# A change to a kernel

A Trainium2 kernel in Tile for eight cores. Each change is traced through the code before it is run; then its result is given, and at the end why.

## The inputs

From the reference program:

~~~python
D_MODEL = 1024
BATCH = 1
SEQ = 256
DEPTH = 1
D_CONV = D_MODEL // 2
CONV_WIDTH = 31
N_RNN_HEADS = 4
RNN_HEAD_DIM = 128
D_RNN = N_RNN_HEADS * RNN_HEAD_DIM
RNN_CHUNK = 64
N_ATT_HEADS = 8
D_LATENT = 128
ATT_HEAD_DIM = 64
D_ATT = N_ATT_HEADS * ATT_HEAD_DIM
N_IDX_HEADS = 4
IDX_HEAD_DIM = 64
TOPK_MAX = 256
Q_BLOCK = 128
N_BUCKETS = 32
MAX_EXACT = N_BUCKETS // 2
MAX_DISTANCE = 128
N_EXPERTS = 32
TOPK_EXPERTS = 4
D_EXPERT = 256
D_SHARED = 256
ROUTE_SCALE = 2.5
MOE_BLOCK = 128
N_BRANCH = 3
DEEPNORM_ALPHA = (2 * DEPTH) ** 0.25
DEEPNORM_BETA = (8 * DEPTH) ** -0.25
LN_EPS = 1e-5
SPLITS = (2 * D_CONV,
          D_RNN, D_RNN, D_RNN, D_RNN,
          N_ATT_HEADS * D_LATENT, D_LATENT,
          N_IDX_HEADS * IDX_HEAD_DIM, IDX_HEAD_DIM, N_IDX_HEADS,
          N_BRANCH * D_MODEL)
N_IN = sum(SPLITS)
kernel_name = "hybrid_conv_hgrn2_dsa_moe_deepnorm"
~~~

The reference program's inputs, by name, type and shape, before any split over the cores:

~~~text
x: bfloat16 [1, 256, 1024]
ln_in_g: bfloat16 [1024]
ln_in_b: bfloat16 [1024]
w_in: bfloat16 [1, 1024, 7620]
b_in: bfloat16 [1, 7620]
conv_dw: bfloat16 [1, 31, 512]
conv_b: bfloat16 [1, 512]
conv_ln_g: bfloat16 [1, 512]
conv_ln_b: bfloat16 [1, 512]
w_conv_proj: bfloat16 [1, 512, 1024]
hgrn_gamma: bfloat16 [1, 512]
hgrn_norm_g: bfloat16 [1, 512]
w_rnn_proj: bfloat16 [1, 512, 1024]
kv_norm_g: bfloat16 [1, 128]
w_uv: bfloat16 [1, 8, 128, 64]
w_att_proj: bfloat16 [1, 512, 1024]
rel_bias: bfloat16 [32, 8]
w_out: bfloat16 [1, 1024, 1024]
ln_mix_g: bfloat16 [1, 1024]
ln_mix_b: bfloat16 [1, 1024]
router_w: bfloat16 [1, 1024, 32]
router_b: bfloat16 [1, 32]
w_expert_gu: bfloat16 [1, 32, 1024, 512]
w_expert_dn: bfloat16 [1, 32, 256, 1024]
w_shared_gu: bfloat16 [1, 1024, 512]
w_shared_dn: bfloat16 [1, 256, 1024]
ln_ffn_g: bfloat16 [1, 1024]
ln_ffn_b: bfloat16 [1, 1024]
~~~

## The kernel

This version passes the check below. Parts that the changes do not touch are left out, as marked.

~~~python
import contextlib
import math
import numpy as np
import concourse.bass as bass
from concourse import mybir
F32 = mybir.dt.float32
F16 = mybir.dt.float16
BF = mybir.dt.bfloat16
AL = mybir.AluOpType
AF = mybir.ActivationFunctionType
AX = mybir.AxisListType
EPS = 1e-5
ALPHA = 2.0 ** 0.25
NEG = -1e30
def input_shard_spec():
    ax = ("core_a", "core_b", "hbm")
    return {
        "x": (None, ax, None),
        "w_expert_gu": (None, ax, None, None),
        "w_expert_dn": (None, ax, None, None),
        "rel_bias": (None, ax),
    }
def _bucket(n):
    nf = np.maximum(n, 1).astype(np.float32)
    large = 16 + (np.log(nf / np.float32(16)) / np.float32(math.log(8.0)) * 16).astype(np.int32)
    return np.where(n < 16, n, np.minimum(large, 31))
def kernel(tc, ins, outs):
    nc = tc.nc
    out = outs[0]
    V, S_, P_, T_ = nc.vector, nc.scalar, nc.gpsimd, nc.tensor
# ... lines 31 to 34 left out
    GR = [list(range(8))]
    TAGS = dict(l1n="ln", l2n="ln", l3n="ln", l1sq="lsq", l2sq="lsq", l3sq="lsq", z1="z", z2="z", m1="fT", m2_="th", pe="gmx", qa="qa", ol="qa",
# ... lines 37 to 78 left out
    NC = 18
# ... lines 80 to 103 left out
    d_row = nc.dram_tensor("d_row", [512], BF)
    with tc.sbuf_pool(name="sb", bufs=1) as sb, tc.psum_pool(name="pp", bufs=8) as pp:
        def ps(dt=F32):
            return pp.tile([128, 512 if dt == F32 else 1024], dt, name="ps", tag="ps")
        def t(name, shape, dt=F32):
            return sb.tile(shape, dt, name=name, tag=TAGS.get(name, name))
# ... lines 110 to 112 left out
        def ld(out, in_):
            i = nc.sync.dma_start(out=out, in_=in_)
            if gate[0] is not None:
                tc.add_manual_dep(i.ins, gate[0].ins.name, dep, reason="load window")
            return i
# ... lines 118 to 127 left out
        def gbload(j, n, f=ld):
            v = ins[n] if len(ins[n].shape) == 1 else ins[n][0]
            f(out=gb[:, j], in_=v.rearrange("(q c) -> q c", q=4))
# ... lines 131 to 140 left out
        def wload(name, off, n):
            w = t(name, [128, 8, n], BF)
            ld(out=w[:], in_=w_in[:, :, bass.ds(off, n)])
            return w
        lp(out=P64[26:34], in_=ins["conv_b"][0].rearrange("(r c) -> r c", c=64))
        lp(out=P64[0:2], in_=ins["kv_norm_g"][0].rearrange("(r c) -> r c", c=64))
        wix = t("wix", [128, 8, 452], BF); ld(out=wix[:], in_=w_in[:, :, 4096:4548])
        wrm = t("wrm", [1, 2]); S_.activation(wrm[:], one32[:, 0:2], AF.Tanh)
        I16 = Cb1[:, 0:128].bitcast(F16)
        rep = Cb1[0:4, 128:256]
# ... lines 151 to 163 left out
        def loads_1():
            wcv = t("wcv", [128, 8, 128], BF)
            ld(out=wcv[:, :, 0:64], in_=w_in[:, :, bass.ds(64 * pid, 64)])
            ld(out=wcv[:, :, 64:128], in_=w_in[:, :, bass.ds(512 + 64 * pid, 64)])
            waq = wload("waq", 3072 + 128 * pid, 128)
            return wcv, waq
        def loads_2():
            oth = 256 * pih + 64 - 64 * pid
            wvg = t("wvg", [128, 8, 192], BF)
            ld(out=wvg[:, :, 0:64], in_=w_in[:, :, bass.ds(2048 + 64 * pid, 64)])
            ld(out=wvg[:, :, 64:128], in_=w_in[:, :, bass.ds(2048 + oth, 64)])
            ld(out=wvg[:, :, 128:192], in_=w_in[:, :, bass.ds(2560 + 64 * pid, 64)])
            wuv = t("wuv", [128, 64], BF)
            ld(out=wuv[:], in_=ins["w_uv"][0, bass.ds(pid, 1)].rearrange("o p v -> (o p) v"))
            ld(out=Cb2[:], in_=d_cb2[:, :])
            return wvg, wuv
        def loads_3():
            wat = t("wat", [64, 8, 128], BF)
            ld(out=wat[:], in_=ins["w_att_proj"][0].rearrange("(r p) n -> p r n", p=64)[:, :, bass.ds(128 * pid, 128)])
            wo = t("wo", [128, 1024], BF)
            ld(out=wo[:], in_=ins["w_out"][0, bass.ds(128 * pid, 128), :])
            wr = t("wr", [128, 8, 32], BF)
            ld(out=wr[:], in_=ins["router_w"][0].rearrange("(k p) n -> p k n", p=128))
            rbb = t("rbb", [32, 32], BF)
            ld(out=rbb[:], in_=ins["router_b"][0:1, :].broadcast_to([32, 32]))
            return wat, wo, wr, rbb
# ... lines 190 to 193 left out
        def load_gu(e, js=(0, 1)):
            v = ins["w_expert_gu"][0, e].rearrange("(k p) n -> p k n", p=128)
            for j in js:
                ld(out=wgu[:, e, 4 * j:4 * j + 4], in_=v[:, 4 * j:4 * j + 4])
        def load_dn(e):
            ld(out=wdn[:, e], in_=ins["w_expert_dn"][0, e].rearrange("(k p) n -> p k n", p=128))
        def load_sh():
            v = ins["w_shared_gu"][0].rearrange("(k p) n -> p k n", p=128)
            ld(out=wsg[:, :, 0:32], in_=v[:, :, bass.ds(32 * pid, 32)])
            ld(out=wsg[:, :, 32:64], in_=v[:, :, bass.ds(256 + 32 * pid, 32)])
            ld(out=wsd[:], in_=ins["w_shared_dn"][0, bass.ds(32 * pid, 32), :])
# ... lines 205 to 216 left out
        part = sb.tile([128, 2, 2, 1024], F16, name="part", tag="part")
        mpart = sb.tile([128, 2, 1024], F16, name="mpart", tag="mpart")
# ... lines 219 to 222 left out
        with tc.collective(replica_groups=GR, shared_outs=[hTh[:], hTl[:], pk1[:], pkc[:], mkT[:], cst[:], crT[:], atT[:], zr[:], h2T[:], grv[:], fin[:], cnr[:]], sems=18) as cc:
            def ag(dst, src, pat, k):
                return cc.remote_dma_broadcast_einops(dst, src, remote_sem=cc.sems[k], repeat=pat)
            gbs = t("gbs", [128, 6, 256])
            def gbcast(j, keep=False):
                q = ps()
                for h in range(2):
                    T_.matmul(q[:, 256 * h:256 * h + 256], lhsT=rep, rhs=gb[:, 2 * j + h], start=True, stop=True)
                if keep:
                    return q[:].rearrange("p (a b) -> p a b", a=2)
                S_.copy(gbs[:, 2 * j:2 * j + 2].rearrange("p a b -> p (a b)"), q[:])
            def warm(n):
                q = ps()
                for _ in range(n):
                    T_.matmul(q[:, 0:256], lhsT=wz[:, 0:128], rhs=wz[:], start=True, stop=True)
            lnp = [None]
            def lnorm(x, j, nm, dst, ssum=None, gbp=None):
                st = t(nm + "st", [128, 3]); m2 = t(nm + "m2", [128, 4])
                if ssum is None:
                    V.tensor_reduce(out=st[:, 0:1], in_=x, axis=AX.X, op=AL.add)
                else:
                    st = ssum
                sqj = t(nm + "sq", [128, 256])
                if j:
                    P_.tensor_scalar(out=st[:, 2:3], in0=st[:, 0:1], scalar1=-1.0, scalar2=None, op0=AL.mult)
                V.scalar_tensor_tensor(out=sqj[:], in0=x, scalar=1.0, in1=x, op0=AL.mult, op1=AL.mult, accum_out=st[:, 1:2])
                if not j:
                    V.tensor_scalar(out=st[:, 2:3], in0=st[:, 0:1], scalar1=-1.0, scalar2=None, op0=AL.mult)
# ... lines 251 to 256 left out
                else:
                    gbp = gbs[:, 2 * j:2 * j + 2]
                V.tensor_scalar(out=m2[:, 2:3], in0=q[:, 0:1], scalar1=q[:, 2:3], scalar2=q[:, 1:2], op0=AL.mult, op1=AL.add)
                lnp[0] = P_.tensor_tensor(out=m2[:, 3:4], in0=m2[:, 2:3], in1=c_half[:, 0:1], op=AL.pow)
                n = t(nm + "n", [128, 256])
                V.scalar_tensor_tensor(out=n[:], in0=x, scalar=q[:, 0:1], in1=gbp[:, 0], op0=AL.subtract, op1=AL.mult)
                for d in dst:
                    V.scalar_tensor_tensor(out=d, in0=n[:], scalar=m2[:, 3:4], in1=gbp[:, 1], op0=AL.mult, op1=AL.add)
            sp_ = [None]
            def split(src, hi, lo):
                sp_[0] = S_.copy(hi, src)
                return V.tensor_tensor(out=lo, in0=src, in1=hi, op=AL.subtract)
# ... lines 269 to 284 left out
            with tc.manual_schedule(engines={mybir.EngineType.PE}):
# ... lines 286 to 289 left out
                with tc.issue_after(lnp[0].ins):
                    U = t("U", [128, 288], F16); P_.memset(U[:], 0.0)
                    PT = t("PT", [128, 3, 128]); P_.memset(PT[:], 0.0)
                    I32 = t("I32", [128, 128]); P_.tensor_copy(I32[:], I16)
                    MQ = [t(f"MQ{l}", [128, 128 >> l, 2], F16 if l > 2 else F32) for l in range(7)]
                    MK = [t(f"MK{l}", [128, 128 >> l, 2], F16 if l > 2 else F32) for l in range(7)]
# ... lines 296 to 300 left out
                def own(x, k):
                    return x[:, 32 * k:32 * k + 32]
                def hv(k, lo=False):
                    return (hTl if lo else hTh)[:, :, 32 * k:32 * k + 32]
                def projT(w, both=False):
                    q = ps()
                    xs = (False, True) if both else (False,)
                    n = 0
                    for lo in xs:
                        for k in range(8):
                            T_.matmul(q[:, 0:256], lhsT=w(k), rhs=hv(k, lo), start=(n == 0), stop=(n == 8 * len(xs) - 1)); n += 1
                    return q
# ... lines 313 to 315 left out
                def idx(o, c0, c1):
                    n = 0
                    for x in (hoh, hol):
                        for k in range(8):
                            T_.matmul(o, lhsT=wix[:, k, c0:c1], rhs=own(x, k), start=(n == 0), stop=(n == 15)); n += 1
# ... lines 321 to 325 left out
                for x in (hoh, hol):
                    for k in range(8):
                        T_.matmul(pk[0:68, 0:32], lhsT=wix[:, k, 384:452], rhs=own(x, k), start=(n == 0), stop=(n == 15)); n += 1
                bch = t("bch", [128, NC]); V.tensor_scalar(out=bch[:], in0=bcf[:], scalar1=0.5, scalar2=None, op0=AL.mult)
                k1 = t("k1", [128, 2, 32], F16); ck = t("ck", [128, 2, 32], F16)
                kif = t("kif", [128, 32])
                for o_ in (0, 64):
                    V.tensor_scalar(out=kif[o_:o_ + 64], in0=pk[0:64, 0:32], scalar1=bcf[0:64, 10:11], scalar2=None, op0=AL.add)
                V.tensor_copy(k1[:, 0], kif[:])
                k1i = V.tensor_tensor(out=k1[:, 1], in0=kif[:], in1=k1[:, 0], op=AL.subtract)
# ... lines 336 to 338 left out
                idx(pq[:, 32:64], 256, 384)
                with tc.issue_after(k1i.ins):
                    qif = t("qif", [64, 4, 32]); qi2 = t("qi2", [128, 128], F16)
                    for h in range(4):
                        r = slice(64 * (h % 2), 64 * (h % 2) + 64)
                        qfi = V.tensor_scalar(out=qif[:, h], in0=pq[r, 32 * (h // 2):32 * (h // 2) + 32], scalar1=bcf[r, 8 + h // 2:9 + h // 2], scalar2=None, op0=AL.add)
                        if h == 0:
                            gate[0] = qfi
# ... lines 347 to 350 left out
                for hf in range(2):
                    T_.matmul(q[64 * hf:64 * hf + 64, 0:16], lhsT=dws[:, hf], rhs=Cb1[0:16, 320:336], start=True, stop=True, tile_position=(0, 64 * hf))
                with tc.issue_after(sp_[0].ins):
                    dwT = t("dwT", [128, 16], BF); S_.copy(dwT[:], q[:, 0:16])
                    rrow = t("rrow", [1, 512], BF); S_.copy(rrow[:], qT5[0:1, :])
                dg = t("dg", [128, 16, 64], BF)
                P_.tensor_tensor(out=dg[:], in0=Cb1[:, 256:320].unsqueeze(1).broadcast_to([128, 16, 64]), in1=dwT[:].unsqueeze(2).broadcast_to([128, 16, 64]), op=AL.mult)
                with tc.issue_after(k1i.ins):
                    w4 = t("w4", [128, 128])
                    V.scalar_tensor_tensor(out=w4[64:68].rearrange("p (h t) -> p h t", h=4), in0=pk[64:68, 0:32].unsqueeze(1).broadcast_to([4, 4, 32]), scalar=bcf[64:68, 13:14], in1=Cf[64:68, 164:292].rearrange("p (h t) -> p h t", h=4), op0=AL.add, op1=AL.mult)
                pw = ps()
                T_.matmul(pw[:, 0:1], lhsT=w4[64:68], rhs=onef[64:68, 0:1], start=True, stop=True)
# ... lines 363 to 366 left out
                for j in range(2):
                    T_.matmul(q[64 * j:64 * j + 64, 0:4], lhsT=P64[:], rhs=pcs[0:35, NC * (2 + j) + 13:NC * (2 + j) + 17], start=True, stop=True, tile_position=(0, 64 * j))
                with tc.issue_after(qli.ins):
                    bcp = t("bcp", [128, 4]); V.tensor_copy(bcp[:], q[:, 0:4])
                with tc.issue_after(qli.ins):
                    bph = t("bph", [128, 4]); V.tensor_scalar(out=bph[:], in0=bcp[:], scalar1=0.5, scalar2=None, op0=AL.mult)
                    kvg = bcp[:, 1:2]
                    qsc = t("qsc", [128, 2]); V.tensor_scalar(out=qsc[:, 0:1], in0=kvg, scalar1=-128.0 ** -0.5, scalar2=None, op0=AL.mult)
                    V.tensor_tensor(out=qsc[:, 1:2], in0=qsc[:, 0:1], in1=bcf[:, 0:1], op=AL.mult)
                    V.tensor_scalar(out=cn[:], in0=pc, scalar1=bcf[:, 17:18], scalar2=None, op0=AL.add)
                warm(4)
                wrq = wload("wrq", 1024 + 128 * pih, 128)
# ... lines 379 to 382 left out
                HK = t("HK", [128, 256], BF)
# ... lines 384 to 396 left out
                for k in range(4, 8):
                    T_.matmul(pf[:, 0:256], lhsT=wrf[:, k], rhs=hv(k), start=(k == 0), stop=(k == 7))
                fT = t("fT", [128, 256]); th = t("th", [128, 256])
                pt32 = part[:].rearrange("p a b c -> p (a b c)").bitcast(F32).rearrange("p (l x) -> p l x", x=256)
                Qf, Kf = pt32[:, 0:4], pt32[:, 4:7]
# ... lines 402 to 404 left out
                T_.matmul(qr[0:32, 0:256], lhsT=Cf[:, 128:160], rhs=rl[:], start=True, stop=True)
                S_.activation(sqc[:], pc, AF.Square, bias=bcf[:, 17:18])
                prs = ps()
                T_.matmul(prs[0:32, 0:1], lhsT=sqc[:], rhs=onef[:, 0:1], start=True, stop=True)
                warm(2)
                S_.activation(th[:], pf[:, 0:256], AF.Tanh, bias=bch[:, 2:3], scale=0.5)
                pq_ = ps()
                for k in range(8):
                    T_.matmul(pq_[:, 0:256], lhsT=wrq[:, k], rhs=hv(k), start=(k == 0), stop=(k == 7))
                thv = th[:].rearrange("p (g b) -> p g b", b=2)
                S_.activation(Kf[:, 0], th[:], AF.Identity, bias=hlf[:, 0:1], scale=-0.5)
                S_.activation(MK[0][:, :, 0], thv[:, :, 1], AF.Identity, bias=hlf[:, 0:1], scale=0.5)
                S_.activation(MQ[0][:, :, 1], thv[:, :, 0], AF.Identity, bias=hlf[:, 0:1], scale=0.5)
                S_.activation(fT[:], th[:], AF.Identity, bias=hlf[:, 0:1], scale=0.5)
                pcv_ = projT(lambda k: wcv[:, k])
                sco = t("sco", [32, 256]); wk = [t("wkA", [32, 256]), t("wkB", [32, 256])]
                scoi = V.tensor_tensor(out=sco[:], in0=qr[0:32, 0:256], in1=cms, op=AL.add)
                cur = sco
                m8 = t("m8", [32, 8, 8])
                for j in range(8):
                    st_ = [V.max(m8[:, j], cur[:]), V.match_replace(out=wk[j % 2][:], in_to_replace=m8[:, j], in_values=cur[:], imm_value=-3e38)]
                    l = j
                    if 0 < l < 7:
                        a_ = MQ[l - 1][:, :, 1].rearrange("p (g b) -> p g b", b=2)
                        b_ = MK[l - 1][:, :, 0].rearrange("p (g b) -> p g b", b=2)
                        with tc.issue_after(st_[0].ins):
                            V.tensor_tensor(out=MQ[l][:, :, 1], in0=a_[:, :, 0], in1=b_[:, :, 0], op=AL.mult)
                        with tc.issue_after(st_[1].ins):
                            V.tensor_tensor(out=MK[l][:, :, 0], in0=a_[:, :, 1], in1=b_[:, :, 1], op=AL.mult)
                    if j == 0:
                        with tc.issue_after(st_[0].ins):
                            V.tensor_scalar(out=rv[0:32, 0, 0:1], in0=prs[0:32, 0:1], scalar1=1.0 / 128, scalar2=EPS, op0=AL.mult, op1=AL.add)
                            P_.tensor_tensor(out=rv[0:32, 0, 1:2], in0=rv[0:32, 0, 0:1], in1=c_half[0:32, 0:1], op=AL.pow)
                    if j == 2:
                        with tc.issue_after(st_[0].ins):
                            V.tensor_scalar(out=rv[0:32, 1], in0=I32[0:32, 0:32], scalar1=rv[0:32, 0, 1:2], scalar2=None, op0=AL.mult)
                            prb = ps()
# ... lines 442 to 445 left out
                    if j == 4:
                        with tc.issue_after(st_[0].ins):
                            cn2 = t("cn2", [128, 32])
                            V.tensor_tensor(out=ck[:, 0], in0=cn[:], in1=prb[:, 0:32], op=AL.mult)
# ... lines 450 to 458 left out
                mki = V.tensor_scalar(out=mk[:], in0=rl[0:32], scalar1=-NEG, scalar2=None, op0=AL.mult)
                S_.activation(Qf[:, 3], pq_[:, 0:256], AF.Identity, bias=bcf[:, 1:2])
                P_.tensor_tensor(out=Qf[:, 0], in0=Qf[:, 3], in1=fT[:], op=AL.mult)
                ths = []
                def gates(b, both=False):
                    q = projT(lambda k: wg[b][:, k], both)
                    g_ = t(f"gt{b}", [128, 256])
                    S_.activation(g_[:], q[:, 0:256], AF.Tanh, bias=bch[:, 3 + b:4 + b], scale=0.5)
                    ths.append(g_)
                def lev(x, l):
                    return (Qf if x else Kf)[:, l] if l < 3 else (Qh if x else Kh)[:, l - 3]
                cth = t("cth", [64, 256])
                S_.activation(cth[:], pcv_[64:128, 0:256], AF.Tanh, bias=bch[64:128, 7:8], scale=0.5)
                S_.activation(cth[:], cth[:], AF.Identity, bias=hlf[0:64, 1:2])
                cva = t("cva", [64, 256]); S_.activation(cva[:], pcv_[0:64, 0:256], AF.Identity, bias=bcf[0:64, 6:7])
                def levop(l, eng):
                    h = 1 << l
                    for x in (0, 1):
                        M = (MQ if x else MK)[l][:].rearrange("p g b -> p (g b)").unsqueeze(2).broadcast_to([128, 256 // h, h])
                        r = eng.tensor_tensor(out=lev(x, l + 1).rearrange("p (g x) -> p g x", x=h), in0=lev(x, l).rearrange("p (g x) -> p g x", x=h), in1=M, op=AL.mult)
                    return r
# ... lines 480 to 482 left out
                P_.tensor_tensor(out=U[64:128, 29:285], in0=cva[:], in1=cth[:], op=AL.mult)
                with tc.issue_after(mki.ins):
                    levop(3, V)
                qa = t("qa", [128, 256]); qah = t("qah", [128, 256], F16); qal = t("qal", [128, 256], F16)
                S_.activation(qa[:], pqa[:, 0:256], AF.Identity, scale=qsc[:, 0:1], bias=qsc[:, 1:2])
                S_.copy(qah[:], qa[:])
                P_.tensor_tensor(out=qal[:], in0=qa[:], in1=qah[:], op=AL.subtract)
                pvt = projT(lambda k: wvg[:, k, 0:128])
                vT = t("vT", [128, 256])
                vTi = S_.activation(vT[:], pvt[:, 0:256], AF.Identity, bias=bcf[:, 11:12])
                q = ps()
                for tt in range(2):
                    T_.transpose(q[:, 128 * tt:128 * tt + 128], vT[:, 128 * tt:128 * tt + 128], I32[:])
                v32 = t("v32", [128, 2, 128]); S_.copy(v32[:].rearrange("p a b -> p (a b)"), q[:, 0:256])
                w32 = t("w32", [128, 64]); wuh = t("wuh", [128, 2, 64], F16)
                with tc.issue_after(vTi.ins):
                    S_.activation(w32[:], wuv[:], AF.Copy, scale=kvg)
                    S_.copy(wuh[:, 0], w32[:])
                P_.tensor_tensor(out=wuh[:, 1], in0=w32[:], in1=wuh[:, 0], op=AL.subtract)
                pcv = ps()
                for tt in range(2):
                    for j in range(16):
                        T_.matmul(pcv[:, 64 * tt:64 * tt + 64], lhsT=U[:, 128 * tt + 2 * j:128 * tt + 2 * j + 128], rhs=dg[:, j], start=(j == 0), stop=False)
                    T_.matmul(pcv[:, 64 * tt:64 * tt + 64], lhsT=pcs[0:35, 4 * NC:4 * NC + 128], rhs=P64[:], start=False, stop=True)
                cvf = t("cvf", [128, 2, 64]); cs = t("cs", [128, 4]); cj = t("cj", [128, 64])
                for tt in range(2):
                    gate[0] = S_.activation(cvf[:, tt], pcv[:, 64 * tt:64 * tt + 64], AF.Copy, accum_out=cs[:, tt:tt + 1])
                    S_.activation(cj[:], pcv[:, 64 * tt:64 * tt + 64], AF.Square, accum_out=cs[:, 2 + tt:3 + tt])
                q = ps(BF)
                for s in range(2):
                    T_.transpose(q[:, 32 * s:32 * s + 32], mk[:, 128 * s:128 * s + 128], Cb2[0:32, 0:32])
                mkp = t("mkp", [128, 64], BF)
                mkpi = V.tensor_copy(mkp[:], q[:, 0:64])
                with tc.issue_after(mkpi.ins):
                    for l in range(4, 7):
                        levop(l, V)
                i3 = ag(mkT[:, 0], mkp[:, 0:32], "R p f -> S p R f", 3) + ag(mkT[:, 1], mkp[:, 32:64], "R p f -> S p R f", 3)
                i4 = ag(cst[:], cs[:], "R p f -> S p R f", 4)
                wg = [wload("wg0", 4548 + 128 * pid, 128)]
                wat, wo, wr, rbb = loads_3()
                load_gu(0, (1,))
                wg += [wload(f"wg{b}", 4548 + 1024 * b + 128 * pid, 128) for b in (1, 2)]
                for j, n in ((2, "ln_mix_g"), (3, "ln_mix_b"), (4, "ln_ffn_g"), (5, "ln_ffn_b")):
                    gbload(j, n)
                cc.wait_inc(cc.sems[17], i17, acquire=[pkc[:]])
                c2 = t("c2", [128, 2, 2, 128], F16)
                q = ps()
                for j in range(2):
                    for s in range(2):
                        for b in range(4):
                            T_.matmul(q[32 * b:32 * b + 32, 256 * j + 128 * s:256 * j + 128 * s + 128], lhsT=pkc[:, 4 * s + b, j, :], rhs=I16, start=True, stop=True, tile_position=(0, 32 * b))
                S_.copy(c2[:].rearrange("p a b c -> p (a b c)"), q[:])
                pls = [ps(), ps()]
                rng = [(slice(0, 128), 0, 4, 128), (slice(128, 384), 0, 8, 0)]
                for tt in range(2):
                    o, r0, r1, hk0 = rng[tt]
                    qs = slice(128 * tt, 128 * tt + 128)
                    pl = pls[tt]
                    T_.matmul(pl[:, o], lhsT=qah[:, qs], rhs=pkc[:, r0:r1, 0, :], start=True, stop=False)
                    T_.matmul(pl[:, o], lhsT=qal[:, qs], rhs=pkc[:, r0:r1, 0, :], start=False, stop=False)
                    T_.matmul(pl[:, o], lhsT=qah[:, qs], rhs=pkc[:, r0:r1, 1, :], start=False, stop=False)
                    T_.matmul(pl[:, o], lhsT=Cb2[:, 128:256], rhs=HK[:, hk0:256], start=False, stop=False)
                cc.wait_inc(cc.sems[3], i3, acquire=[mkT[:]])
                for tt in range(2):
                    o = rng[tt][0]
                    pl = pls[tt]
                    for s in range(1 + tt):
                        T_.matmul(pl[:, o.start + 128 * s:o.start + 128 * s + 128], lhsT=mkT[:, s, 4 * tt:4 * tt + 4, :].rearrange("p a b -> p (a b)"), rhs=Cb2[:, 0:128], start=False, stop=(s == tt))
                def mmg(o, kl_, ks, qs, ql_=None, **kw):
                    T_.matmul(o, lhsT=lev(0, kl_)[:, ks], rhs=(Qf[:, 3] if ql_ == "d" else lev(1, kl_))[:, qs], start=True, stop=True, **kw)
                pd = ps()
                for li, l in ((5, 0), (4, 0), (3, 1), (2, 2), (1, 3), (0, 4)):
                    for b in range(8):
                        tl_, bb = b // 4, b % 4
                        sl_ = slice(32 * b, 32 * b + 32)
                        mmg(pd[32 * bb:32 * bb + 32, 64 * li + 32 * tl_:64 * li + 32 * tl_ + 32], l, sl_, sl_, "d" if li == 5 else None, tile_position=(0, 32 * bb))
                mx = t("mx", [128, 6]); pe = t("pe", [128, 384]); pn = t("pn", [128, 384], F16)
                for tt in range(2):
                    o = rng[tt][0]
                    pl = pls[tt]
                    V.tensor_reduce(out=mx[:, tt:tt + 1], in_=pl[:, o], axis=AX.X, op=AL.min)
                    S_.activation(pe[:, o], pl[:, o], AF.Exp, bias=mx[:, tt:tt + 1], scale=-1.0, accum_out=mx[:, 2 + tt:3 + tt])
                    V.reciprocal(mx[:, 4 + tt:5 + tt], mx[:, 2 + tt:3 + tt])
                    pni = V.tensor_scalar(out=pn[:, o], in0=pe[:, o], scalar1=mx[:, 4 + tt:5 + tt], scalar2=None, op0=AL.mult)
                pb = ps()
                for tl_ in range(2):
                    o = 128 * tl_
                    mmg(pb[0:64, o + 64:o + 128], 6, slice(o, o + 64), slice(o + 64, o + 128), tile_position=(0, 0))
                    mmg(pb[0:32, o + 32:o + 64], 5, slice(o, o + 32), slice(o + 32, o + 64), tile_position=(0, 0))
                    mmg(pb[64:96, o + 96:o + 128], 5, slice(o + 64, o + 96), slice(o + 96, o + 128), tile_position=(0, 64))
                mmg(pb[:, 256:384], 7, slice(0, 128), slice(128, 256))
                gmx = t("gmx", [128, 384])
                V.tensor_tensor(out=gmx[:].rearrange("p (l a x) -> p l a x", l=6, a=2), in0=pd[:, 0:384].rearrange("p (l a x) -> p l a x", l=6, a=2), in1=Cb2[:, 320:512].rearrange("p (l x) -> p l x", l=6).unsqueeze(2).broadcast_to([128, 6, 2, 32]), op=AL.mult)
                gr = t("gr", [128, 2, 32])
                gri = V.tensor_reduce(out=gr[:], in_=gmx[:].rearrange("p (l x) -> p x l", l=6), axis=AX.X, op=AL.add)
                pbv = pb[:, 0:256].rearrange("p (a b) -> p a b", a=2)
                S_.copy(PT[0:64, 0:2, 64:128], pbv[0:64, :, 64:128])
                S_.copy(PT[0:32, 0:2, 32:64], pbv[0:32, :, 32:64])
                S_.copy(PT[64:96, 0:2, 96:128], pbv[64:96, :, 96:128])
                S_.copy(PT[:, 2], pb[:, 256:384])
                crp = t("crp", [128, 256], F16)
                pgt = ps()
                for k in range(4):
                    T_.matmul(pgt[0:64, 0:256], lhsT=wvg[:, k, 128:192], rhs=hv(k), start=(k == 0), stop=(k == 7))
                q = ps(F16)
                for j in range(3):
                    T_.transpose(q[:, 128 * j:128 * j + 128], pn[:, 128 * j:128 * j + 128], I16)
                for k in range(4, 8):
                    T_.matmul(pgt[0:64, 0:256], lhsT=wvg[:, k, 128:192], rhs=hv(k), start=(k == 0), stop=(k == 7))
                pT = t("pT", [128, 384], F16)
                pTi = S_.copy(pT[:], q[:, 0:384])
                pol = ps()
                for j in range(2):
                    T_.matmul(pol[:, 0:128], lhsT=c2[:, j, 0], rhs=pT[:, 0:128], start=(j == 0), stop=(j == 1))
                n = 0
                for j in range(2):
                    for s in range(2):
                        T_.matmul(pol[:, 128:256], lhsT=c2[:, j, s], rhs=pT[:, 128 + 128 * s:256 + 128 * s], start=(n == 0), stop=(n == 3)); n += 1
                olh = t("olh", [128, 256], F16); oll = t("oll", [128, 256], F16)
                with tc.issue_after(pTi.ins):
                    split(pol[:, 0:256], olh[:], oll[:])
                for bb in range(4):
                    with (contextlib.nullcontext() if bb > 1 else tc.issue_after(sp_[0].ins)):
                        ptc = (V.tensor_copy if bb > 1 else S_.copy)(PT[32 * bb:32 * bb + 32, 0:2, 32 * bb:32 * bb + 32], gr[32 * bb:32 * bb + 32])
                po = ps()
                T_.matmul(po[:, 0:128], lhsT=PT[:, 0], rhs=v32[:, 0], start=True, stop=True)
                T_.matmul(po[:, 128:256], lhsT=PT[:, 2], rhs=v32[:, 0], start=True, stop=False)
                T_.matmul(po[:, 128:256], lhsT=PT[:, 1], rhs=v32[:, 1], start=False, stop=True)
                cc.wait_inc(cc.sems[4], i4, acquire=[cst[:]])
                cm_ = t("cm_", [128, 12])
                V.tensor_reduce(out=cm_[:, 0:4], in_=cst[:].rearrange("p r f -> p f r"), axis=AX.X, op=AL.add)
                V.tensor_scalar(out=cm_[:, 0:4], in0=cm_[:, 0:4], scalar1=1.0 / 512, scalar2=None, op0=AL.mult)
                V.tensor_tensor(out=cm_[:, 4:6], in0=cm_[:, 0:2], in1=cm_[:, 0:2], op=AL.mult)
                cml = V.scalar_tensor_tensor(out=cm_[:, 6:8], in0=cm_[:, 2:4], scalar=EPS, in1=cm_[:, 4:6], op0=AL.add, op1=AL.subtract)
                cmi = P_.tensor_tensor(out=cm_[:, 8:10], in0=cm_[:, 6:8], in1=c_half[:, 0:2], op=AL.pow)
                cn_ = t("cn_", [128, 2, 64], F16)
                q = ps(F16)
                for tt in range(2):
                    with tc.issue_after(gri.ins):
                        V.tensor_scalar(out=cn_[:, tt], in0=cvf[:, tt], scalar1=cm_[:, tt:tt + 1], scalar2=cm_[:, 8 + tt:9 + tt], op0=AL.subtract, op1=AL.mult)
                    T_.transpose(q[0:64, 128 * tt:128 * tt + 128], cn_[:, tt], I16)
                pv = ps()
                T_.matmul(pv[0:64, 0:256], lhsT=wuh[:, 0], rhs=olh[:], start=True, stop=False)
                T_.matmul(pv[0:64, 0:256], lhsT=wuh[:, 1], rhs=olh[:], start=False, stop=False)
                T_.matmul(pv[0:64, 0:256], lhsT=wuh[:, 0], rhs=oll[:], start=False, stop=True)
                cth2 = t("cth2", [64, 256]); cy = t("cy", [64, 256])
                with tc.issue_after(ptc.ins):
                    S_.activation(cth2[:], q[0:64, 0:256], AF.Tanh, bias=bph[0:64, 3:4], scale=bph[0:64, 2:3])
                V.tensor_scalar(out=cy[:], in0=q[0:64, 0:256], scalar1=bph[0:64, 2:3], scalar2=bph[0:64, 3:4], op0=AL.mult, op1=AL.add)
                V.scalar_tensor_tensor(out=crp[0:64], in0=cth2[:], scalar=1.0, in1=cy[:], op0=AL.add, op1=AL.mult)
                gates(0)
                rs = t("rs", [128, 6])
                S_.activation(th[:, 0:128], po[:, 0:128], AF.Square, accum_out=rs[:, 0:1])
                S_.activation(th[:, 128:256], po[:, 128:256], AF.Square, accum_out=rs[:, 1:2])
                with tc.issue_after(cml.ins):
                    V.tensor_scalar(out=rs[:, 2:4], in0=rs[:, 0:2], scalar1=4.0 / 128, scalar2=4.0 * EPS, op0=AL.mult, op1=AL.add)
                P_.tensor_tensor(out=rs[:, 4:6], in0=rs[:, 2:4], in1=c_half[:, 0:2], op=AL.pow)
                ro = t("ro", [128, 2, 64], F16)
                for tt in range(2):
                    V.tensor_scalar(out=ro[:, tt], in0=po[:, 128 * tt:128 * tt + 64], scalar1=rs[:, 4 + tt:5 + tt], scalar2=None, op0=AL.mult)
                atp = t("atp", [64, 256], F16)
                S_.copy(atp[:], pv[0:64, 0:256])
                i6 = ag(atT[:], atp[:], "R p f -> S p R f", 6)
                gth = t("gth", [64, 256]); gg = t("gg", [64, 256])
                S_.activation(gth[:], pgt[0:64, 0:256], AF.Tanh, scale=0.5, bias=bch[0:64, 12:13])
                S_.activation(gg[:], gth[:], AF.Identity, scale=bcp[0:64, 0:1], bias=bcp[0:64, 0:1])
                q = ps(F16)
                for tt in range(2):
                    T_.transpose(q[0:64, 128 * tt:128 * tt + 128], ro[:, tt], I16)
                gate[0] = V.tensor_tensor(out=crp[64:128], in0=q[0:64, 0:256], in1=gg[:], op=AL.mult)
                i5 = ag(crT[:], crp[:], "R p f -> S p R f", 5)
                load_gu(1)
                load_gu(2, (0,))
                gates(1)
                gates(2)
                warm(8)
                gbcast(1)
                gbcast(2)
                cc.wait_inc(cc.sems[5], i5, acquire=[crT[:]])
                py0, py1 = ps(), ps()
                for r in range(8):
                    T_.matmul(py0[:, 0:256], lhsT=wcr[0:64, r], rhs=crT[0:64, r], start=(r == 0), stop=(r == 7))
                    T_.matmul(py1[:, 0:256], lhsT=wcr[64:128, r], rhs=crT[64:128, r], start=(r == 0), stop=(r == 7))
                mg = t("mg", [128, 256]); m1 = t("m1", [128, 256]); m2_ = t("m2_", [128, 256])
                V.scalar_tensor_tensor(out=mg[:], in0=ths[0][:], scalar=1.0, in1=py0[:, 0:256], op0=AL.add, op1=AL.mult)
                V.scalar_tensor_tensor(out=m1[:], in0=ths[1][:], scalar=1.0, in1=py1[:, 0:256], op0=AL.add, op1=AL.mult)
                V.tensor_tensor(out=mg[:], in0=mg[:], in1=m1[:], op=AL.add)
                cc.wait_inc(cc.sems[6], i6, acquire=[atT[:]])
                py2 = ps()
                for r in range(8):
                    T_.matmul(py2[:, 0:256], lhsT=wat[:, r], rhs=atT[:, r], start=(r == 0), stop=(r == 7))
                warm(5)
                mh = t("mh", [128, 256], F16)
                sv = "k (s p i) -> k i s p"
                sf = lambda x, i: x.rearrange(sv, s=8, i=2)[:, i]
                for i in range(2):
                    o = slice(128 * i, 128 * i + 128)
                    so = lambda x: x[:, o].rearrange("k (s p) -> k s p", s=8)
                    V.scalar_tensor_tensor(out=so(m2_), in0=sf(ths[2][:], i), scalar=1.0, in1=sf(py2[:, 0:256], i), op0=AL.add, op1=AL.mult)
                    V.tensor_tensor(out=so(mh), in0=sf(mg[:], i), in1=so(m2_), op=AL.add)
                for i in range(2):
                    for n in range(2):
                        q = ps()
                        sl2 = slice(512 * n, 512 * n + 512)
                        T_.matmul(q[:], lhsT=mh[:, 128 * i:128 * i + 128], rhs=wo[:, sl2], start=True, stop=True)
                        gate[0] = (V.tensor_copy if n else S_.copy)(part[:, 0, i, sl2], q[:])
                def a2a(dst, src, k):
                    inc = 0
                    for i in range(2):
                        inc += cc.remote_dma_broadcast_einops(dst[64 * i:64 * i + 64], src[:, i], remote_sem=cc.sems[k], rearrange="R (S p) (q c) -> S (q p) R c", sizes=dict(q=4, p=16))
                    return inc
                i7 = a2a(zr[:, 0], part[:, 0], 7)
                load_sh()
                load_gu(2, (1,))
                load_gu(3, (0,))
                warm(20)
                zs = ps()
                cc.wait_inc(cc.sems[7], i7, acquire=[zr[:, 0]])
                for r in range(8):
                    T_.matmul(zs[:, 0:256], lhsT=Cb2[:, 1024:1152].bitcast(F16), rhs=zr[:, 0, r], start=(r == 0), stop=(r == 7))
                warm(7)
                z1 = t("z1", [128, 256]); h2 = t("h2", [128, 256])
                rb5 = t("rb5", [32, 32])
                with tc.issue_after(gate[0].ins):
                    V.tensor_scalar(out=rb5[:], in0=rbb[:], scalar1=0.5, scalar2=None, op0=AL.add)
                zst = t("zst", [128, 3])
                V.scalar_tensor_tensor(out=z1[:], in0=ho[:], scalar=ALPHA, in1=zs[:, 0:256], op0=AL.mult, op1=AL.add, accum_out=zst[:, 0:1])
                h2rows = t("h2hi", [128, 256], F16)
                lnorm(z1[:], 1, "l2", (h2rows[:], h2[:]), zst)
                warm(16)
                h2h, h2l = own_T(h2[:], h2rows, "h2")
                i12 = 0
                for i in range(2):
                    i12 += cc.remote_dma_broadcast_einops(h2t[:, i], h2rows[64 * i:64 * i + 64], remote_sem=cc.sems[12], repeat="R (q p) c -> S (R p) (q c)", sizes=dict(q=4, p=16))
                i8 = ag(h2T[:], h2h, "R p f -> S p R f", 8)
                q = ps()
                n = 0
                for x in (h2h, h2l):
                    for k in range(8):
                        T_.matmul(q[0:32, 0:32], lhsT=own(x, k), rhs=wr[:, k], start=(n == 0), stop=(n == 15)); n += 1
                warm(12)
                sc = t("sc", [32, 6, 32]); r8 = t("r8", [32, 8]); rs2 = t("rs2", [32, 4])
                S_.activation(sc[:, 0], q[0:32, 0:32], AF.Tanh, scale=0.5)
                V.scalar_tensor_tensor(out=sc[:, 1], in0=sc[:, 0], scalar=0.5, in1=rb5[:], op0=AL.mult, op1=AL.add)
                S_.activation(sc[:, 3], sc[:, 0], AF.Identity, bias=hlf[0:32, 0:1], scale=0.5)
                V.max(r8[:], sc[:, 1])
                V.memset(r8[:, 4:8], -1e30)
                V.match_replace(out=sc[:, 2], in_to_replace=r8[:], in_values=sc[:, 1], imm_value=-3e38)
                V.scalar_tensor_tensor(out=sc[:, 4], in0=sc[:, 2], scalar=-1e38, in1=sc[:, 3], op0=AL.is_lt, op1=AL.mult, accum_out=rs2[:, 0:1])
                V.reciprocal(rs2[:, 1:2], rs2[:, 0:1])
                g16 = t("g16", [32, 32], F16)
                gate[0] = V.tensor_scalar(out=g16[:], in0=sc[:, 4], scalar1=rs2[:, 1:2], scalar2=1.25, op0=AL.mult, op1=AL.mult)
                i9 = 0
                for i in range(2):
                    i9 += cc.remote_dma_broadcast_einops(grv[:, i], g16[16 * i:16 * i + 16], remote_sem=cc.sems[9], rearrange="R p (S e) -> S (R p) e")
                load_gu(3, (1,))
                for e in range(4):
                    load_dn(e)
                cc.wait_inc(cc.sems[8], i8, acquire=[h2T[:]])
                def h2v(k):
                    return h2T[:, :, 32 * k:32 * k + 32]
                pa_ = ps()
                for k in range(8):
                    T_.matmul(pa_[0:32, 0:256], lhsT=wsg[:, k, 0:32], rhs=h2v(k), start=(k == 0), stop=(k == 7))
                U16 = Cb2[:, 704:832].bitcast(F16)
                O16 = Cb2[:, 832:960].bitcast(F16)
                iot = Cb2[:, 960:1024].bitcast(F16)
                cc.wait_inc(cc.sems[9], i9, acquire=[grv[:]])
                s01 = t("s01", [128, 2, 4], F16); pm = t("pm", [128, 8], F16)
                V.tensor_scalar(out=s01[:], in0=grv[:], scalar1=0.0, scalar2=None, op0=AL.is_gt)
                q = ps()
                T_.matmul(q[:, 0:4], lhsT=U16, rhs=s01[:, 0], start=True, stop=True)
                T_.matmul(q[:, 4:8], lhsT=U16, rhs=s01[:, 1], start=True, stop=False)
                T_.matmul(q[:, 4:8], lhsT=O16, rhs=s01[:, 0], start=False, stop=True)
                qc = ps()
                for i in range(2):
                    T_.matmul(qc[:, 0:4], lhsT=O16, rhs=s01[:, i], start=(i == 0), stop=(i == 1))
                V.scalar_tensor_tensor(out=pm[:], in0=s01[:].rearrange("p a b -> p (a b)"), scalar=-1024.0, in1=q[:, 0:8], op0=AL.mult, op1=AL.add)
                Sel = t("Sel", [128, 8, 64], F16); SelW = t("SelW", [128, 8, 64], F16)
                V.tensor_tensor(out=Sel[:], in0=iot.unsqueeze(1).broadcast_to([128, 8, 64]), in1=pm[:].unsqueeze(2).broadcast_to([128, 8, 64]), op=AL.is_equal)
                P_.tensor_tensor(out=SelW[:], in0=Sel[:], in1=grv[:].rearrange("p a b -> p (a b)").unsqueeze(2).broadcast_to([128, 8, 64]), op=AL.mult)
                for k in range(8):
                    T_.matmul(pa_[0:32, 256:512], lhsT=wsg[:, k, 32:64], rhs=h2v(k), start=(k == 0), stop=(k == 7))
                cnt = t("cnt", [128, 2]); cni = t("cni", [128, 1], mybir.dt.int32)
                V.tensor_reduce(out=cnt[:], in_=qc[:, 0:4].rearrange("p (a b) -> p a b", a=2), axis=AX.X, op=AL.max)
                i15 = ag(cnr[:], cnt[:], "R p f -> S p R f", 15)
                sht = t("sht", [32, 256]); hs16 = t("hs16", [32, 256], F16)
                S_.activation(sht[:], pa_[0:32, 0:256], AF.Tanh, scale=0.5)
                V.scalar_tensor_tensor(out=sht[:], in0=sht[:], scalar=1.0, in1=pa_[0:32, 0:256], op0=AL.add, op1=AL.mult)
                tov = "p (s i x) -> p i s x"
                for i in range(2):
                    V.scalar_tensor_tensor(out=hs16[:, 128 * i:128 * i + 128].rearrange("p (s x) -> p s x", s=8), in0=sht[:].rearrange(tov, s=8, i=2)[:, i], scalar=0.5, in1=pa_[0:32, 256:512].rearrange(tov, s=8, i=2)[:, i], op0=AL.mult, op1=AL.mult)
                cc.wait_inc(cc.sems[12], i12, acquire=[hTl[:]])
                xg = hTh
                for kk in range(4):
                    q = ps()
                    for j in range(2):
                        k = 2 * kk + j
                        for i in range(2):
                            T_.matmul(q[:, 256 * j:256 * j + 256], lhsT=h2t[:, i, 128 * k:128 * k + 128], rhs=Sel[:, 4 * i:4 * i + 4].rearrange("p a b -> p (a b)"), start=(i == 0), stop=(i == 1))
                    (V.tensor_copy if kk % 2 else S_.copy)(xg[:, 2 * kk:2 * kk + 2].rearrange("p a b -> p (a b)"), q[:])
                hid = t("hid", [128, 4, 2, 64], F16)
                for e in range(4):
# ... lines 786 to 789 left out
                    et = t(f"et{e % 2}", [128, 128]); ea = t(f"ea{e % 2}", [128, 128])
                    S_.activation(et[:], q[:, 0:128], AF.Tanh, scale=0.5)
                    V.scalar_tensor_tensor(out=ea[:], in0=et[:], scalar=1.0, in1=q[:, 0:128], op0=AL.add, op1=AL.mult)
                    V.tensor_tensor(out=hid[:, e].rearrange("p a b -> p (a b)"), in0=ea[:], in1=q[:, 128:256], op=AL.mult)
                SWT = t("SWT", [128, 2, 2, 128], F16)
# ... lines 795 to 824 left out
                z2 = t("z2", [128, 256]); yst = t("yst", [128, 3]); fo = t("fo", [128, 256], BF)
                V.scalar_tensor_tensor(out=z2[:], in0=h2[:], scalar=ALPHA, in1=ys[:, 0:256], op0=AL.mult, op1=AL.add, accum_out=yst[:, 0:1])
                lnorm(z2[:], 2, "l3", (fo[:],), yst)
                ov = out[0].rearrange("(r p i) c -> i r p c", r=8, i=2)
# ... lines 829 to 834 left out
                nmax = nc.values_load(cni[0:1, 0:1], min_val=0, max_val=256)
                with tc.If(nmax > 64):
                    ovg = t("ovg", [128, 8], F16)
                    V.scalar_tensor_tensor(out=ovg[:], in0=pm[:], scalar=64.0 - 1024.0, in1=grv[:].rearrange("p a b -> p (a b)"), op0=AL.is_ge, op1=AL.mult)
# ... lines 839 to 843 left out
                    for e in range(4):
# ... lines 845 to 848 left out
                        for f in range(2):
                            q = ps()
                            for j in range(2):
                                for k in range(8):
                                    T_.matmul(q[:, 256 * j:256 * j + 256], lhsT=wgu[:, e, k, 256 * j + 128 * f:256 * j + 128 * f + 128], rhs=h2v(k), start=(k == 0), stop=(k == 7))
                            S_.activation(ett[:], q[:, 0:256], AF.Tanh, scale=0.5)
                            V.scalar_tensor_tensor(out=ett[:], in0=ett[:], scalar=1.0, in1=q[:, 0:256], op0=AL.add, op1=AL.mult)
                            V.tensor_tensor(out=eaa[:], in0=ett[:], in1=q[:, 256:512], op=AL.mult)
                            for i in range(2):
# ... lines 858 to 868 left out
                    for r in range(8):
                        T_.matmul(q[:, 0:256], lhsT=I16, rhs=zr[:, 1, r], start=(r == 0), stop=(r == 7))
                    V.scalar_tensor_tensor(out=z2[:], in0=q[:, 0:256], scalar=1.0, in1=z2[:], op0=AL.mult, op1=AL.add, accum_out=yst[:, 0:1])
                    lnorm(z2[:], 2, "l3", (fo[:],), yst)
                    fin2 = hTh[:].rearrange("p (i r) x -> p i (r x)", i=2).bitcast(BF)
# ... lines 874 to 880 left out
~~~

## The check

Each version is built for the chip and then run in the instruction-level simulator with its race detector on. The run must end, and the outputs must be finite and agree with the reference within bounds. A version can fail by a data race, a semaphore race, a deadlock, NaN or inf, wrong values, a read of memory that it has not written, or a refusal by the build. The simulator fills memory that was never written with NaN and refuses most reads of bytes that still belong to an earlier tile. Tile gives a tile its slot at its first write; tiles of one tag take their slots in the order in which the code first writes them, while other ready work may be reordered; a deadlock over slots is found when the kernel is built.

## Change 1, to the kernel above

~~~diff
--- before.py
+++ after.py
@@ -625,27 +625,28 @@
                 T_.matmul(pv[0:64, 0:256], lhsT=wuh[:, 0], rhs=olh[:], start=True, stop=False)
                 T_.matmul(pv[0:64, 0:256], lhsT=wuh[:, 1], rhs=olh[:], start=False, stop=False)
                 T_.matmul(pv[0:64, 0:256], lhsT=wuh[:, 0], rhs=oll[:], start=False, stop=True)
-                cth2 = t("cth2", [64, 256]); cy = t("cy", [64, 256])
-                with tc.issue_after(ptc.ins):
-                    S_.activation(cth2[:], q[0:64, 0:256], AF.Tanh, bias=bph[0:64, 3:4], scale=bph[0:64, 2:3])
-                V.tensor_scalar(out=cy[:], in0=q[0:64, 0:256], scalar1=bph[0:64, 2:3], scalar2=bph[0:64, 3:4], op0=AL.mult, op1=AL.add)
-                V.scalar_tensor_tensor(out=crp[0:64], in0=cth2[:], scalar=1.0, in1=cy[:], op0=AL.add, op1=AL.mult)
-                gates(0)
                 rs = t("rs", [128, 6])
                 S_.activation(th[:, 0:128], po[:, 0:128], AF.Square, accum_out=rs[:, 0:1])
-                S_.activation(th[:, 128:256], po[:, 128:256], AF.Square, accum_out=rs[:, 1:2])
+                thi = S_.activation(th[:, 128:256], po[:, 128:256], AF.Square, accum_out=rs[:, 1:2])
                 with tc.issue_after(cml.ins):
                     V.tensor_scalar(out=rs[:, 2:4], in0=rs[:, 0:2], scalar1=4.0 / 128, scalar2=4.0 * EPS, op0=AL.mult, op1=AL.add)
                 P_.tensor_tensor(out=rs[:, 4:6], in0=rs[:, 2:4], in1=c_half[:, 0:2], op=AL.pow)
                 ro = t("ro", [128, 2, 64], F16)
                 for tt in range(2):
                     V.tensor_scalar(out=ro[:, tt], in0=po[:, 128 * tt:128 * tt + 64], scalar1=rs[:, 4 + tt:5 + tt], scalar2=None, op0=AL.mult)
+                cth2 = t("cth2", [64, 256]); cy = t("cy", [64, 256])
+                with tc.issue_after(thi.ins):
+                    S_.activation(cth2[:], q[0:64, 0:256], AF.Tanh, bias=bph[0:64, 3:4], scale=bph[0:64, 2:3])
+                V.tensor_scalar(out=cy[:], in0=q[0:64, 0:256], scalar1=bph[0:64, 2:3], scalar2=bph[0:64, 3:4], op0=AL.mult, op1=AL.add)
+                V.scalar_tensor_tensor(out=crp[0:64], in0=cth2[:], scalar=1.0, in1=cy[:], op0=AL.add, op1=AL.mult)
+                gates(0)
                 atp = t("atp", [64, 256], F16)
                 S_.copy(atp[:], pv[0:64, 0:256])
                 i6 = ag(atT[:], atp[:], "R p f -> S p R f", 6)
-                gth = t("gth", [64, 256]); gg = t("gg", [64, 256])
-                S_.activation(gth[:], pgt[0:64, 0:256], AF.Tanh, scale=0.5, bias=bch[0:64, 12:13])
-                S_.activation(gg[:], gth[:], AF.Identity, scale=bcp[0:64, 0:1], bias=bcp[0:64, 0:1])
+                with tc.issue_after(thi.ins):
+                    gth = t("gth", [64, 256]); gg = t("gg", [64, 256])
+                    S_.activation(gth[:], pgt[0:64, 0:256], AF.Tanh, scale=0.5, bias=bch[0:64, 12:13])
+                    S_.activation(gg[:], gth[:], AF.Identity, scale=bcp[0:64, 0:1], bias=bcp[0:64, 0:1])
                 q = ps(F16)
                 for tt in range(2):
                     T_.transpose(q[0:64, 128 * tt:128 * tt + 128], ro[:, tt], I16)
~~~

### Trace

1. The diff has one hunk, in five parts.
   - (a) The `cth2`/`cy`/`crp[0:64]`/`gates(0)` block leaves its place directly after the `pv` matmuls.
   - (b) The second Square into `th[:, 128:256]` is bound to the new name `thi`.
   - (c) The `rs`/`ro` block now precedes the moved block.
   - (d) `cth2` is put under `tc.issue_after(thi.ins)` instead of `ptc.ins`.
   - (e) `gth` and `gg` go under `tc.issue_after(thi.ins)`.

   No shape, slice, semaphore index or tag name is edited.

2. Names. Does the moved `cth2` still read the right `q`? The last binding before it is `q = ps(F16)` above the `cn_` transposes. The lines now between (`rs`, the Squares, `pow`, `ro`) do not bind `q`. `gates` binds its own local `q`. The rebinding `q = ps(F16)` for the `ro` transposes comes after `gg`. So `cth2` and `cy` read the `cn_` transposes, columns 0:256 of partitions 0:64, written by `tt` = 0 and 1. `thi` is bound before both uses.

3. PE order. The code lies under `manual_schedule` for PE, so the PE sequence matters. Before: `cn_` transposes, three `pv` matmuls, eight `gates(0)` matmuls, two `ro` transposes. After: the same, because the `rs`/`ro` block holds no PE instruction and `gates(0)` still precedes the `ro` transposes.

4. PSUM slots, tag `ps`, eight of them. First writes run `pls[0]`, `pls[1]`, `pd`, `pb`, `pgt`, `q(pn)`, `pol`, `po`, then `q(cn)`, `pv`, gate 0, `q(ro)`, gate 1, gate 2. At eight apart in this order stand `pls[0]` and `q(cn)`, `pls[1]` and `pv`, `pd` and gate 0, `pb` and `q(ro)`, `pgt` and gate 1. `pd` ends with `gmx`, and `pb` with the `PT` copies. None of these readers moved. Only `pgt` is now held to a later reader, `gth` behind `thi`. `thi` needs `po`, already fourth after `pb`; `po` needs no slot of `pgt`. Gate 1 comes later on PE, and neither `thi` nor `gth` needs it, so even if it had to wait for `pgt` there is no cycle.

5. Can the new edge on `cth2` close a cycle? `thi` waits for the `po` matmuls, which wait for `PT` copies (`bb` 0, 1 on ACT, 2, 3 on DVE), `v32` and `pb`. None needs `cth2`, `cy`, `crp` or gate 0. `cth2` itself waits for `q(cn)` and `bph`. The edge points backward in the code.

6. What did dropping `ptc` lose? At `bb` = 3, `ptc` is `V.tensor_copy`, a DVE instruction, while `cth2` is on ACT. `issue_after` adds an edge only for instructions on the named instruction's engine, so the old block added none. The data order into `cth2` comes from tile tracking of `q` and `bph`.

7. DVE neighbours. `rs[:, 2:4]` waits for both accumulators and for `cml`; GpSimd then fills `rs[:, 4:6]`; `ro` with `tt` 0 reads columns 4 and `tt` 1 column 5. Then `cy` and `crp[0:64]`. If DVE waits at `ro`, does anything upstream need `cy`? The Squares need `po` only, and GpSimd needs `rs` only. No loop. `crp[64:128]` still follows, and `i5` sends `crp` after both halves are tracked as written. The Trainium skill's page on VectorE performance modes warns that a same-engine read after write is not safe by issue order alone; Tile's tracking supplies those waits, so moving these lines, with each writer still ahead of its reader, does not strip them.

8. `th` reuse. The Squares overwrite `th`, whose earlier readers (`Kf[:, 0]`, `MK[0]`, `MQ[0]`, `fT`) come long before. `m2_` shares tag `th` and is first written after `py2`, still later.

9. Tags of `cth2`, `cy`, `ro`, `gth`, `gt0` lie partly in omitted lines. Were `ro` and `cth2` to share one slot, `cth2` would now wait for the `ro` transposes, which follow gate 0's matmuls; those do not need `cth2`, so even that ends. Unseen pairings are not judged further.

10. Operands and sends. `gth` reads PSUM `pgt` on ACT with `bch` from SBUF, as printed earlier; ACT may read PSUM. `i6` remains before `i5`, with semaphores 6 and 5; the waits for `i5` and `i6` are untouched. `ths` still receives gates 0, 1, 2 in order.

11. Weighing: no fault appears in the printed lines. The riskiest new access is the late read of `q(cn)` by `cth2` and `cy`; its slot stays held until those readers finish, and the `ro` transposes write another tile, bound only after. The remaining risk is slot pairing in hidden tags. The forecast is a pass.

Verdict before the run: it passes the check (chance of passing: 90 in 100).

### Result

The version passed the check.

## Why change 1 passed

A near version read memory that it had not written, or went out of bounds:

~~~text
concourse.bass_interp.WorkerFailure: Worker process crashed during simulation: 1 (exit code 1), 2 (exit code 1), 3 (exit code 1), 4 (exit code 1), 5 (exit code 1), 6 (exit code 1), 7 (exit code 1), 8 (exit code 1)
Worker 1 raised RuntimeError: Attempt to read data for sbuf tensor crp_762 (id: 132) accessed memory that's partially uninitialized
(The other workers' errors are in this exception's `raised`, and on stderr.)
~~~

From that version to this one:

~~~diff
--- before.py
+++ after.py
@@ -626,5 +626,4 @@
                 T_.matmul(pv[0:64, 0:256], lhsT=wuh[:, 1], rhs=olh[:], start=False, stop=False)
                 T_.matmul(pv[0:64, 0:256], lhsT=wuh[:, 0], rhs=oll[:], start=False, stop=True)
-                gates(0)
                 rs = t("rs", [128, 6])
                 S_.activation(th[:, 0:128], po[:, 0:128], AF.Square, accum_out=rs[:, 0:1])
@@ -636,4 +635,10 @@
                 for tt in range(2):
                     V.tensor_scalar(out=ro[:, tt], in0=po[:, 128 * tt:128 * tt + 64], scalar1=rs[:, 4 + tt:5 + tt], scalar2=None, op0=AL.mult)
+                cth2 = t("cth2", [64, 256]); cy = t("cy", [64, 256])
+                with tc.issue_after(thi.ins):
+                    S_.activation(cth2[:], q[0:64, 0:256], AF.Tanh, bias=bph[0:64, 3:4], scale=bph[0:64, 2:3])
+                V.tensor_scalar(out=cy[:], in0=q[0:64, 0:256], scalar1=bph[0:64, 2:3], scalar2=bph[0:64, 3:4], op0=AL.mult, op1=AL.add)
+                V.scalar_tensor_tensor(out=crp[0:64], in0=cth2[:], scalar=1.0, in1=cy[:], op0=AL.add, op1=AL.mult)
+                gates(0)
                 atp = t("atp", [64, 256], F16)
                 S_.copy(atp[:], pv[0:64, 0:256])
~~~

The easiest place to break is `crp`. It is one tile filled in two halves: `crp[0:64]` by `V.scalar_tensor_tensor(out=crp[0:64], in0=cth2[:], ...)` and `crp[64:128]` by the `gate[0]` multiply with `gg`. Then `i5 = ag(crT[:], crp[:], "R p f -> S p R f", 5)` sends all 128 partitions.

The change moves the first writer. What keeps the version right is that this line, with `cth2` and `cy` before it, is set down again after `ro` and so still before `i5`. Tile then records the write ahead of the send and makes the send wait for it.

The near version lacks those lines: the diff from it adds `cth2`, `cy` and the `crp[0:64]` write. Otherwise it only moves `gates(0)`, which does not touch `crp`. There only partitions 64 to 127 of `crp` are written. All eight workers stop, and the one message shown, from worker 1, reports "sbuf tensor crp_762 ... partially uninitialized". The message names the tile but not the reading instruction; the only read of `crp` in the printed lines is the `i5` send.

The rule comes from the check: a version fails by a read of memory that it has not written.

The moved read of `q` also holds: its last binding is the tile that the `cn_` transposes write, until `q = ps(F16)` for `ro`.

On a chip. No chip run of this version is shown, and a pass in the simulator leaves that open.

The trace in hindsight. The forecast was right. The deciding point stands in step 7: "`i5` sends `crp` after both halves are tracked as written". Step 11 ranked the `q` read as riskiest; the near version failed for want of the write of `crp[0:64]`, which the trace passed over in half a sentence. Recounted: the `ps` order of step 4, from `pls[0]` to gate 2, agrees with the code, and eight apart gives its pairs; step 6's `ptc` at `bb` = 3 is on DVE, as said. Step 4's "Only `pgt` is now held to a later reader" holds only among the earlier slot holders it lists: `q(cn)` too is now held to later readers, `cth2` and `cy`, as step 11 says. Step 9 rested on left-out tag lines; the pass settles that no pairing there fails the check.

To carry over. When a block that writes one part of a tile is moved, check that every part of the tile still has a writer before the first whole-tile read, here the `crp[:]` send, and that a reused name such as `q` is still bound to the same tile.
